# A change to a kernel

A Trainium2 kernel in Tile. Each change is traced through the code before it is run; then its result is given, and at the end why.

## The inputs

From the reference program:

~~~python
D_MODEL = 1024
BATCH = 1
SEQ = 256
DEPTH = 2
CHUNK = 64
N_META = 16
CONV_WIDTH = 31
POOL_WINDOWS = (2, 4, 8, 16)
N_POOL_GROUPS = len(POOL_WINDOWS)
POOL_GROUP = D_MODEL // N_POOL_GROUPS
D_FF = 2816
N_EXPERTS = 8
TOP_K = 2
D_FF_EXPERT = 3584
N_MIX_A = (DEPTH + 1) // 2
N_MIX_B = DEPTH // 2
N_DENSE = (DEPTH + 1) // 2
N_MOE = DEPTH // 2
RMS_EPS = 1e-6
LN_EPS = 1e-5
DEPTH_2 = 1
HEAD_DIM = 64
NSA_HEADS = 8
NSA_KV_GROUPS = 2
NSA_HPG = NSA_HEADS // NSA_KV_GROUPS
NSA_WIDTH = NSA_HEADS * HEAD_DIM
NSA_KV_WIDTH = NSA_KV_GROUPS * HEAD_DIM
CMP_LEN = 32
CMP_STRIDE = 16
CMP_HIDDEN = 2 * HEAD_DIM
SLC_BLOCK = 64
SLC_TOPN = 16
WINDOW = 512
MOBA_HEADS = 8
MOBA_WIDTH = MOBA_HEADS * HEAD_DIM
MOBA_BLOCK = 256
MOBA_TOPK = 3
TOTAL_HEADS = NSA_HEADS + MOBA_HEADS
Q_CHUNK = 32
COL_WIDTHS = (NSA_WIDTH, 6 * NSA_KV_WIDTH, 3 * NSA_HEADS, NSA_WIDTH, 3 * MOBA_WIDTH, MOBA_WIDTH, 2 * D_MODEL)
DEPTH_3 = 1
LRU_W = 256
LRU_BLOCKS = 4
LRU_BLOCK_W = LRU_W // LRU_BLOCKS
def setup_inputs(seed=0):
    out = dict(first_inputs(seed))
    for name, value in second_inputs(seed + 1).items():
        if name != "x":
            out[name + "_2"] = value
    for name, value in third_inputs(seed + 2).items():
        if name != "x":
            out[name + "_3"] = value
    return out
def setup_inputs(seed=0):
    import zlib
    import numpy as np
    out = dict(_drawn_inputs(seed))
    spreads = {}
    factors = {'cmp_pe_k_2': 8.0,
     'norm_mix_g_3': 5.151,
     'lru_ba_3': 26.22,
     'lru_bx_3': 8.0,
     'mlstm_ig_b_3': 64.0,
     'norm_ffn_g_3': 5.549,
     'final_norm_g_3': 7.673}
    for name, (base, spread) in spreads.items():
        noise = np.random.default_rng([zlib.crc32(name.encode()), seed]).standard_normal(out[name].shape)
        drawn = base * np.exp(spread * noise) if base else spread * noise
        out[name] = __import__('jax').numpy.asarray(drawn.astype(out[name].dtype))
    for name, factor in factors.items():
        out[name] = (out[name] * factor).astype(out[name].dtype)
    return out
~~~

## The kernel

This version passes the check below. Parts that the changes do not touch are left out, as marked.

~~~python
from contextlib import ExitStack
import concourse.bass as bass
import concourse.tile as tile
from concourse import mybir
F32 = mybir.dt.float32
F32R = mybir.dt.float32r
I32 = mybir.dt.int32
AF = mybir.ActivationFunctionType
OP = mybir.AluOpType
AX = mybir.AxisListType
PSUM = bass.MemoryType.PSUM
P = 128
D = 1024
KC = D // P
SEQ = 256
NMETA = 16
T0 = SEQ + NMETA
TAPS = 31
FF = 2816
NE = 8
FE = 3584
HD = 64
BIG = 1e30
def f(x):
    return x.bitcast(F32)
class Kit:
    def __init__(self, ctx, tc):
        self.tc, self.nc = tc, tc.nc
        self.rows, self.pre, self.pieces = {}, {}, 2
        self.const = ctx.enter_context(tc.tile_pool(name="const", bufs=1, reuse_waits="tile"))
        self.rawp = ctx.enter_context(tc.tile_pool(name="rawp", bufs=8))
        self.hip = ctx.enter_context(tc.tile_pool(name="hip", bufs=3))
        self.lop = ctx.enter_context(tc.tile_pool(name="lop", bufs=3))
        self.ps = ctx.enter_context(tc.tile_pool(name="ps", bufs=1, space=PSUM))
        nc = self.nc
        jp = self.const.tile([P, P], F32, name="jp")
        nc.gpsimd.iota(jp, pattern=[[1, P]], base=0, channel_multiplier=-1,
                       allow_small_or_imprecise_dtypes=True)
        self.ident = self.const.tile([P, P], F32, name="ident")
        nc.vector.tensor_scalar(self.ident, jp, 0.0, None, op0=OP.is_equal)
        self.identr = self.const.tile([P, P], F32R, name="identr")
        nc.vector.tensor_copy(self.identr, self.ident)
        self.upper = self.const.tile([P, P], F32, name="upper")
        nc.vector.tensor_scalar(self.upper, jp, 0.0, None, op0=OP.is_gt)
        self.jp = jp
        self.slots = self.const.tile([P, 2 * P], F32, name="slots")
        nc.gpsimd.iota(self.slots, pattern=[[1, 2 * P]], base=0, channel_multiplier=0,
                       allow_small_or_imprecise_dtypes=True)
        self.mean_w = self.const.tile([P, P], F32, name="mean_w")
        nc.vector.memset(self.mean_w, 1.0 / D)
        self.ones = self.const.tile([P, P], F32, name="ones")
        nc.vector.memset(self.ones, 1.0)
        self.eps = self.const.tile([P, 2], F32, name="eps")
        nc.vector.memset(self.eps[:, 0:1], 1e-6)
        nc.vector.memset(self.eps[:, 1:2], 1e-5)
    def mm_tile(self, shape, name="mm"):
        return self.ps.tile(shape, F32, tag="mm", name=name, bufs=4)
    def acc_tile(self, shape, name="acc"):
        return self.ps.tile(shape, F32, tag="acc", name=name, bufs=2)
    def tp_tile(self, shape, dt=F32, name="tp"):
        return self.ps.tile(shape, dt, tag="tp", name=name, bufs=2)
    def stream(self, parts, key=None):
        raw = self.pre.pop(key, None) if key is not None else None
        return self.parts_of(self.load(parts) if raw is None else raw)
    def load(self, parts):
        nc = self.nc
        if not isinstance(parts, (list, tuple)):
            parts = [parts]
        a = parts[0].shape[1]
        n = sum(v.shape[2] for v in parts)
        raw = self.rawp.tile([P, a, n], F32, tag="raw", name="raw")
        at = 0
        for v in parts:
            nc.sync.dma_start(raw[:, :, at:at + v.shape[2]], v)
            at += v.shape[2]
        return raw
    def parts_of(self, raw):
        nc = self.nc
        _, a, n = raw.shape
        hi = self.hip.tile([P, a, n], F32R, tag="whi", name="whi")
        lo = self.lop.tile([P, a, n], F32R, tag="wlo", name="wlo")
        step = -(-a // self.pieces)
        for k in range(0, a, step):
            ks = slice(k, min(k + step, a))
            nc.scalar.copy(hi[:, ks, :], raw[:, ks, :])
            nc.vector.tensor_sub(lo[:, ks, :], raw[:, ks, :], f(hi[:, ks, :]))
        return hi, lo
    def mm3(self, out, lhi, llo, rhi, rlo, start, stop):
        mm = self.nc.tensor.matmul
        mm(out, lhi, rhi, start=start, stop=False)
        mm(out, lhi, rlo, start=False, stop=False)
        mm(out, llo, rhi, start=False, stop=stop)
    def split(self, hi, lo, src):
        self.nc.scalar.copy(hi, src)
        self.nc.vector.tensor_sub(lo, src, f(hi))
    def row_bcast(self, pool, vec, name):
        t = pool.tile([P, D], F32, name=name)
        self.nc.gpsimd.dma_start(t, bass.AP(tensor=vec.tensor, offset=vec.offset,
                                            ap=[[0, P], [1, D]]))
        return t
    def load_vectors(self, name, queue, groups):
        nc = self.nc
        R = sum(ap.shape[0] for _, ap in groups)
        vec = self.const.tile([P, KC, R], F32, name=name)
        at = 0
        with self.tc.tile_pool(name=name + "r", bufs=1, reuse_waits="tile") as pool:
            vr = pool.tile([R, D], F32, name=name + "r")
            if any(ap.shape[1] < D for _, ap in groups):
                nc.vector.memset(vr, 0.0)
            for names, ap in groups:
                for k, n in enumerate(names):
                    self.rows[n] = vec, at + k
                queue.dma_start(vr[at:at + ap.shape[0], 0:ap.shape[1]], ap)
                at += ap.shape[0]
            tp = self.tp_tile([P, KC, 64])
            for c in range(KC):
                nc.tensor.transpose(tp[:, c, 0:R], vr[:, c * P:(c + 1) * P], self.ident[0:R, 0:R])
            nc.vector.tensor_copy(vec, tp[:, :, 0:R])
    def v(self, name, c, k=0):
        vec, r = self.rows[name]
        return vec[:, c, r + k:r + k + 1]
    def add_square(self, pool, ss, x, c, tag="sq", bufs=2):
        sq = pool.tile(list(x.shape), F32, tag=tag, name="sq", bufs=bufs)
        self.nc.scalar.activation(sq, x, AF.Square)
        self.nc.tensor.matmul(ss, self.mean_w, sq, start=c == 0, stop=c == KC - 1)
    def rstd(self, pool, r, ss):
        self.nc.scalar.activation(r, ss, AF.Sqrt, bias=self.eps[:, 0:1])
        self.nc.vector.reciprocal(r, r)
    def warm(self, func, after, square=False):
        junk = self.const.tile([1, 2], F32, name="warm", bufs=2)
        src = after[0:1, 0:1]
        if square:
            self.nc.scalar.activation(junk[:, 0:1], src, AF.Square)
            src = junk[:, 0:1]
        self.nc.scalar.activation(junk[:, 1:2], src, func)
    def gain_split(self, hi, lo, src, gain, c):
        g = self.v(gain, c)
        self.nc.scalar.activation(hi, src, AF.Copy, scale=g)
        self.nc.vector.scalar_tensor_tensor(lo, src, g, f(hi), op0=OP.mult, op1=OP.subtract)
    def row_rstd(self, pool, x, name="rr", tag="junk"):
        nc = self.nc
        ss = pool.tile([P, 2], F32, name=name)
        for i in range(2):
            junk = pool.tile([P, D], F32, tag=tag, name="junk")
            nc.scalar.activation(junk, x[:, i, :], AF.Square, accum_out=ss[:, i:i + 1])
        nc.scalar.activation(ss, ss, AF.Sqrt, bias=self.eps[:, 0:1], scale=1.0 / D)
        nc.vector.reciprocal(ss, ss)
        return ss
    def row_norm_turn(self, pool, hi, lo, x, gain, tmp=None):
        nc = self.nc
        r = self.row_rstd(pool, x)
        xn = pool.tile([P, 2, D], F32, name="xnr")
# ... lines 153 to 161 left out
    def proj_cols(self, w, hi, lo, n, evac, width=P):
        whi, wlo = w
        for j in range(whi.shape[2] // width):
            ps = self.mm_tile([P, n])
            s = slice(j * width, (j + 1) * width)
            for k in range(KC):
                self.mm3(ps[0:width], whi[:, k, s], wlo[:, k, s], hi[:, k, :], lo[:, k, :],
                         k == 0, k == KC - 1)
            evac(j, ps)
    def proj_rows(self, ws, hi, lo, evac):
        n = ws[0][0].shape[2]
        ps = [self.mm_tile([P, n], name=f"pr{i}") for i in range(2)]
        done = 0
        for whi, wlo in ws:
# ... lines 176 to 184 left out
    def turn_split(self, hi, lo, src, n):
        for c in range(n):
            tp = self.tp_tile([P, 2 * P])
            for i in range(2):
                self.nc.tensor.transpose(tp[:, i * P:(i + 1) * P], src[:, i, c * P:(c + 1) * P], self.ident)
            self.split(hi[:, c, :], lo[:, c, :], tp)
    def out_rows(self, w, hi, lo, nk, evac):
        ps = [[(self.mm_tile if i else self.acc_tile)([P, 512], name=f"po{i}{h}") for h in range(2)]
              for i in range(2)]
        for k0 in range(0, nk, 2):
            whi, wlo = self.stream(w[:, k0:k0 + 2, :])
            for k in range(2):
                for i in range(2):
                    ts = slice(i * P, (i + 1) * P)
                    for h in range(2):
                        ns = slice(h * 512, (h + 1) * 512)
                        self.mm3(ps[i][h], hi[:, k0 + k, ts], lo[:, k0 + k, ts], whi[:, k, ns],
                                 wlo[:, k, ns], k0 + k == 0, k0 + k == nk - 1)
        for i in range(2):
            for h in range(2):
                evac(i, slice(h * 512, (h + 1) * 512), ps[i][h])
def view(w):
    return w.rearrange("(k p) n -> p k n", p=P)
def first_dense(K, I, xT, r1):
    tc, nc = K.tc, K.nc
    with ExitStack() as s0:
        main = s0.enter_context(tc.tile_pool(name="l0", bufs=1, reuse_waits="tile"))
        uhi = main.tile([P, KC, T0], F32R, name="uhi")
        ulo = main.tile([P, KC, T0], F32R, name="ulo")
        r = main.tile([P, T0], F32, name="r")
        with ExitStack() as s1:
            inp = s1.enter_context(tc.tile_pool(name="inp", bufs=1, reuse_waits="tile"))
            xr = inp.tile([P, 2, D], F32, name="xr")
            mr = inp.tile([NMETA, D], F32, name="mr")
# ... lines 219 to 238 left out
        with tc.tile_pool(name="conv", bufs=1, reuse_waits="tile") as cv:
            conformer(K, I, cv, uhi, ulo, r)
        r = main.tile([P, T0], F32, name="r2")
        with tc.tile_pool(name="ffn0", bufs=1, reuse_waits="tile") as fp:
            ss = K.tp_tile([P, T0], name="ss2")
            W = view(I["conv_w_pw2"][0])
            vhi = fp.tile([P, KC, T0], F32R, name="vhi")
            vlo = fp.tile([P, KC, T0], F32R, name="vlo")
            for t in range(4):
                w = K.stream(W[:, :, t * 256:(t + 1) * 256])
                def ev(j, ps):
                    c = 2 * t + j
                    nc.vector.scalar_tensor_tensor(xT[:, c, :], ps, K.v("b_pw2", c), xT[:, c, :],
                                                   op0=OP.add, op1=OP.add)
                    K.gain_split(vhi[:, c, :], vlo[:, c, :], xT[:, c, :], "ffn0", c)
                    K.add_square(fp, ss, xT[:, c, :], c)
# ... lines 255 to 257 left out
            NF = FF // P
            own = [fp.tile([P, NF - KC, T0], F32R, name=f"h{n}") for n in ("hi", "lo")]
            hhi, hlo = ([o[:, k, :] for k in range(NF - KC)] + [u[:, k, :] for k in range(KC)]
                        for o, u in zip(own, (uhi, ulo)))
            WG, WU = view(I["ffn_w_gate"][0]), view(I["ffn_w_up"][0])
            gate_up_cols(K, fp, lambda t: WG[:, :, t * 256:(t + 1) * 256],
                         lambda t: WU[:, :, t * 256:(t + 1) * 256], vhi, vlo, r, hhi, hlo, T0)
            WD = view(I["ffn_w_down"][0])
# ... lines 266 to 283 left out
def conformer(K, I, cv, uhi, ulo, r):
    nc = K.nc
    y = cv.tile([P, KC, T0], F32, name="y")
    vec, row = K.rows["taps"]
    taps = vec[:, :, row:row + TAPS]
    t_hi = cv.tile([P, KC, TAPS], F32R, name="t_hi")
    t_lo = cv.tile([P, KC, TAPS], F32, name="t_lo")
    nc.scalar.copy(t_hi, taps)
    nc.vector.tensor_sub(t_lo, taps, f(t_hi))
    part7 = cv.tile([P, P], F32, name="part7")
    nc.vector.memset(part7, 1.0 / (7 * P))
    PC = 7
    def conv_vector(c, up):
        def tap(k):
            if k == 0:
                nc.vector.tensor_scalar(y[:, c, :], up[:, 0:T0], K.v("taps", c), K.v("b_dw", c),
                                        op0=OP.mult, op1=OP.add)
            else:
                nc.vector.scalar_tensor_tensor(y[:, c, :], up[:, k:k + T0], K.v("taps", c, k), y[:, c, :],
                                               op0=OP.mult, op1=OP.add)
        return tap
    def conv_tensor(c, h, l, taps=TAPS):
        pc = K.acc_tile([P, T0])
        for k0 in range(0, taps, PC):
            nk = min(PC, taps - k0)
            dh = cv.tile([P, PC, P], F32R, name="dh", bufs=4)
            dl = cv.tile([P, PC, P], F32R, name="dl", bufs=4)
# ... lines 311 to 319 left out
    W = view(I["conv_w_pw1"][0])
    m0 = cv.tile([P, T0], F32, name="m0")
    ups = []
    for t in range(4):
# ... lines 324 to 326 left out
        def ev_g(j, ps):
            sg = cv.tile([P, T0], F32, name="sg", bufs=2)
            nc.vector.tensor_mul(sg, ps, r)
            nc.scalar.activation(sg, sg, AF.Sigmoid, bias=K.v("b_g", 2 * t + j))
            sig[j] = sg
        def ev_a(j, ps):
            up = cv.tile([P, TAPS - 1 + T0], F32, name="up", bufs=7)
            nc.vector.memset(up[:, 0:TAPS - 1], 0.0)
            nc.vector.tensor_mul(up[:, TAPS - 1:], ps, r)
            nc.vector.scalar_tensor_tensor(up[:, TAPS - 1:], up[:, TAPS - 1:], K.v("b_a", 2 * t + j),
                                           sig[j], op0=OP.add, op1=OP.mult)
            h = l = None
            if t >= 2:
                h = cv.tile([P, TAPS - 1 + T0], F32R, name="uh", bufs=4)
                l = cv.tile([P, TAPS - 1 + T0], F32R, name="ul", bufs=4)
                K.split(h, l, up)
            ups.append((up, h, l))
# ... lines 344 to 356 left out
    ps = K.mm_tile([P, T0])
# ... lines 358 to 370 left out
    dm = cv.tile([P, T0], F32, tag="up", name="dm", bufs=7)
    nc.vector.tensor_copy(dm, dp)
    var = cv.tile([P, T0], F32, tag="up", name="var", bufs=7)
# ... lines 374 to 383 left out
def gate_up_cols(K, pool, wg_of, wu_of, uhi, ulo, r, hhi, hlo, n):
    nc = K.nc
    for t in range(FF // 256):
        wg = K.stream(wg_of(t))
        wu = K.stream(wu_of(t))
        sg = {}
        def ev_g(j, ps):
            s = pool.tile([P, n], F32, name="sgl", bufs=2)
            if r is None:
                nc.scalar.activation(s, ps, AF.Silu)
            else:
                nc.vector.tensor_mul(s, ps, r)
                nc.scalar.activation(s, s, AF.Silu)
            sg[j] = s
        def ev_u(j, ps):
            h = pool.tile([P, n], F32, name="hid", bufs=2)
            nc.vector.tensor_mul(h, ps, sg[j])
            if r is not None:
                nc.vector.tensor_mul(h, h, r)
            K.split(hhi[2 * t + j], hlo[2 * t + j], h)
        K.proj_cols(wg, uhi, ulo, n, ev_g)
        K.proj_cols(wu, uhi, ulo, n, ev_u)
def first_pool(K, I, xT, r):
    tc, nc = K.tc, K.nc
    with ExitStack() as s0:
        pp = s0.enter_context(tc.tile_pool(name="pool", bufs=1, reuse_waits="tile"))
        whi, wlo = K.stream(I["pool_w_group"][0].rearrange("g (k p) n -> p (g k) n", p=P))
        hi = pp.tile([P, KC, SEQ], F32R, name="plhi")
        lo = pp.tile([P, KC, SEQ], F32R, name="pllo")
        xg, cur = {}, {}
        for g in (3, 2, 1, 0):
            xg[g] = pp.tile([P, 2, T0], F32, name="xg", bufs=4)
# ... lines 416 to 418 left out
        for g in (3, 2, 1, 0):
# ... lines 420 to 423 left out
            while step < w:
                nxt = pp.tile([P, 2, T0], F32, name=f"pw{g}", bufs=2)
# ... lines 426 to 428 left out
        for g in (1, 0, 2, 3):
            cs = slice(2 * g, 2 * g + 2)
            d = pp.tile([P, 2, SEQ], F32, name="pd", bufs=2)
# ... lines 432 to 443 left out
class Moe:
    def __init__(self, K, I, pool, h3T, row, wr, g, i8, slots):
        self.K, self.I, self.pool, self.row = K, I, pool, row
        tc, nc = K.tc, K.nc
        self.comb = pool.tile([P, 2, NE], F32, name="comb")
        self.slot = pool.tile([P, 2, NE], F32, name="slot")
        self.rms = pool.tile([P, 2], F32, name="rms")
        self.over = pool.tile([1, 1], I32, name="over")
        self.xhi = pool.tile([P, 2, D], F32R, name="xhi")
        self.xlo = pool.tile([P, 2, D], F32R, name="xlo")
        self.iota = slots
        with ExitStack() as s:
            tmp = s.enter_context(tc.tile_pool(name="route", bufs=1, reuse_waits="tile"))
# ... lines 457 to 462 left out
            sq = tmp.tile([P, 2, 2], F32, name="sq")
            for i in range(2):
                for h in range(2):
# ... lines 466 to 471 left out
                    xr = tmp.tile([P, 512], F32, name="xr", bufs=2)
                    nc.gpsimd.tensor_mul(xr, row[:, i, ns], g[:, ns])
                    K.split(self.xhi[:, i, ns], self.xlo[:, i, ns], xr)
            for i in range(2):
                for h in range(2):
                    junk = tmp.tile([P, 512], F32, name="xr", bufs=2)
# ... lines 478 to 483 left out
    def choose(self, tmp, pl, i8):
        K = self.K
        nc = K.nc
        L = tmp.tile([P, 2, NE], F32, name="L")
        nc.vector.tensor_copy(L, pl)
        m = self.pool.tile([P, 2, 2], F32, name="m")
        ix = tmp.tile([P, 2, 2], F32, name="ix")
        oh = [self.pool.tile([P, 2, NE], F32, name=f"oh{k}") for k in range(2)]
        L2 = tmp.tile([P, 2, NE], F32, name="L2")
        t = tmp.tile([P, 2, NE], F32, name="t")
# ... lines 494 to 505 left out
        M = tmp.tile([P, 2, NE], F32, name="M")
# ... lines 507 to 513 left out
        mx = tmp.tile([P, 1], F32, name="mx")
# ... lines 515 to 520 left out
    def combine(self):
        nc, tmp, m, oh = self.K.nc, self.pool, self.m, self.oh
        e = tmp.tile([P, 2, 3], F32, name="e")
        t = tmp.tile([P, 2, NE], F32, name="tc")
# ... lines 525 to 533 left out
    def pair(self, pool, e0, base):
        K = self.K
        nc = K.nc
        sel = pool.tile([P, 2, 2 * P], F32R, name="sel", bufs=1)
        selT = pool.tile([P, 2, SEQ], F32R, name="selT", bufs=2)
        gh = pool.tile([P, KC, 2 * P], F32R, name="gh", bufs=2)
        gl = pool.tile([P, KC, 2 * P], F32R, name="gl", bufs=2)
# ... lines 541 to 553 left out
        rs = pool.tile([P, 2], F32, name="rs", bufs=2)
# ... lines 555 to 565 left out
    def expert(self, pool, e, j, gathered):
        K, I = self.K, self.I
# ... lines 568 to 571 left out
        WG, WU, WD = (view(I[n][0, e]) for n in ("moe_w_gate", "moe_w_up", "moe_w_down"))
        NB = FE // 512
        py = [K.acc_tile([P, 512], name=f"py{h}") for h in range(2)]
        down = None
        def run_down(d):
            b, hh, hl = d
            for q0 in range(0, 4, 2):
                whi, wlo = K.stream(WD[:, 4 * b + q0:4 * b + q0 + 2, :])
                for q in range(2):
                    k = 4 * b + q0 + q
                    qs = slice((q0 + q) * P, (q0 + q + 1) * P)
                    for h in range(2):
                        ns = slice(h * 512, (h + 1) * 512)
                        K.mm3(py[h], hh[:, qs], hl[:, qs], whi[:, q, ns], wlo[:, q, ns],
                              k == 0, k == 4 * NB - 1)
        for b in range(NB):
# ... lines 588 to 597 left out
            sg = pool.tile([P, 512], F32, name="msg", bufs=2)
# ... lines 599 to 606 left out
            hh = pool.tile([P, 512], F32R, name="mhh", bufs=2)
            hl = pool.tile([P, 512], F32R, name="mhl", bufs=2)
# ... lines 609 to 611 left out
        for h in range(2):
            ns = slice(h * 512, (h + 1) * 512)
            yh = pool.tile([P, 512], F32R, name="yh", bufs=1)
            yl = pool.tile([P, 512], F32R, name="yl", bufs=1)
# ... lines 616 to 623 left out
    def run(self, pool, base):
        nxt = self.pair(pool, 0, base)
        if base == 0:
            self.combine()
        for e in range(NE):
            j = e % 2
            if j == 0:
                cur = nxt
            elif e + 1 < NE:
                nxt = self.pair(pool, e + 1, base)
            self.expert(pool, e, j, cur)
def router_weights(K, I, pool):
    nc = K.nc
    wr = pool.tile([P, KC, NE], F32, name="wr")
    nc.scalar.dma_start(wr, view(I["moe_w_router"][0]))
    for c in range(KC):
        nc.vector.tensor_scalar(wr[:, c, :], wr[:, c, :], K.v("ffn1", c), None, op0=OP.mult)
    i8 = pool.tile([P, 2, NE], F32, name="i8")
    nc.gpsimd.iota(i8, pattern=[[0, 2], [1, NE]], base=0, channel_multiplier=0,
                   allow_small_or_imprecise_dtypes=True)
    return wr, K.row_bcast(pool, I["ffn_norm_g"][1], "gffn"), i8
def first_moe(K, I, h3T, row, router, routed, cap=P):
    tc, nc = K.tc, K.nc
    with ExitStack() as s0:
        pool = s0.enter_context(tc.tile_pool(name="moe", bufs=1, reuse_waits="tile"))
        moe = Moe(K, I, pool, h3T, row, *router, K.slots)
        routed()
        with tc.tile_pool(name="moe_a", bufs=1, reuse_waits="tile") as work:
            moe.run(work, 0)
        most = nc.values_load(moe.over[0:1, 0:1], min_val=0, max_val=SEQ)
        with tc.If(most > cap):
            with tc.tile_pool(name="moe_b", bufs=1, reuse_waits="tile") as work:
                moe.run(work, P)
    K.pieces = 2
def first_norm(K, I, row):
    nc = K.nc
    with K.tc.tile_pool(name="fnorm", bufs=1, reuse_waits="tile") as pool:
        g = K.row_bcast(pool, I["final_norm_g"], "gfin")
        r = K.row_rstd(pool, row)
        for i in range(2):
            nc.vector.scalar_tensor_tensor(row[:, i, :], row[:, i, :], r[:, i:i + 1], g,
                                           op0=OP.mult, op1=OP.mult)
def slopes():
    return [float(2.0 ** (-8.0 * i / 16)) for i in range(1, 17)]
def second_block(K, I, x):
    tc, nc = K.tc, K.nc
    W = view(I["w_in_2"][0])
    sl = slopes()
    with ExitStack() as s0:
        b2 = s0.enter_context(tc.tile_pool(name="b2", bufs=1, reuse_waits="tile"))
        uhi = b2.tile([P, KC, SEQ], F32R, tag="big0", name="uhi")
        ulo = b2.tile([P, KC, SEQ], F32R, tag="big1", name="ulo")
# ... lines 676 to 679 left out
        with tc.tile_pool(name="b2n", bufs=1, reuse_waits="tile") as tmp:
            K.row_norm_turn(tmp, uhi, ulo, x, "pre2")
        qa = b2.tile([P, 4, SEQ], F32, tag="f0", name="qa")
# ... lines 683 to 686 left out
        dm = b2.tile([P, 3 * P], F32, name="dm")
# ... lines 688 to 692 left out
        kT = b2.tile([P, 2, SEQ], F32, name="kT")
        vr = b2.tile([P, 2, 2, P], F32, name="vr")
        vtp = s0.enter_context(tc.tile_pool(name="b2v", bufs=1, reuse_waits="tile"))
        for b in range(2):
            w = K.stream(W[:, :, 768 + 256 * b:1024 + 256 * b])
            def ev(j, ps):
                if j == 0:
                    nc.scalar.copy(kT[:, b, :], ps)
                    return
                vt = vtp.tile([P, SEQ], F32, name="vt", bufs=1)
                nc.scalar.copy(vt, ps)
                tp = K.tp_tile([P, 2, P])
                for i in range(2):
                    nc.tensor.transpose(tp[:, i, :], vt[:, i * P:(i + 1) * P], K.ident)
                nc.vector.tensor_copy(vr[:, b], tp)
            K.proj_cols(w, uhi, ulo, SEQ, ev)
        kcT = b2.tile([P, 2, 15], F32, name="kcT")
        vblk = b2.tile([P, 8, HD], F32, name="vblk")
        with tc.tile_pool(name="b2c", bufs=1, reuse_waits="tile") as tmp:
            compress(K, I, W, tmp, uhi, ulo, kcT, vblk)
        gates = b2.tile([P, 2, 24], F32, name="gates")
        with tc.tile_pool(name="b2g", bufs=1, reuse_waits="tile") as tmp:
            def ev_gate(j, ps):
                gt = tmp.tile([24, SEQ], F32, name="gt")
                nc.scalar.activation(gt, ps[0:24], AF.Sigmoid)
                tp = K.tp_tile([P, 2, 24])
                for i in range(2):
                    nc.tensor.transpose(tp[:, i, :], gt[:, i * P:(i + 1) * P], K.ident[0:24, 0:24])
                nc.vector.tensor_copy(gates, tp)
            K.proj_cols(K.stream(W[:, :, 1280:1304]), uhi, ulo, SEQ, ev_gate, width=24)
        qb = b2.tile([P, 4, SEQ], F32, tag="f1", name="qb")
        kb = b2.tile([P, 4, SEQ], F32, tag="f2", name="kb")
        for t in range(4):
            w = K.stream(W[:, :, 1816 + 256 * t:2072 + 256 * t])
            def ev(j, ps):
                if t < 2:
                    nc.scalar.activation(qb[:, 2 * t + j, :], ps, AF.Copy, scale=HD ** -0.5)
                else:
                    nc.scalar.copy(kb[:, 2 * t - 4 + j, :], ps)
            K.proj_cols(w, uhi, ulo, SEQ, ev)
        vb = b2.tile([P, 2, 512], F32, tag="f3", name="vb")
        rows_of(K, W, 2840, uhi, ulo, lambda i, ps: nc.scalar.copy(vb[:, i, :], ps))
        oa = b2.tile([P, 2, 512], F32, tag="oa", name="oa")
        cmp_attention(K, b2, qa, kcT, vblk, gates, oa, sl)
        wk = s0.enter_context(tc.tile_pool(name="b2w", bufs=1, reuse_waits="tile"))
        ob = wk.tile([P, 2, 512], F32, tag="ob", name="ob")
# ... lines 739 to 747 left out
        z = [wk.tile([P, 2, 512], F32, tag=f"z{b}", name=f"z{b}") for b in range(2)]
        rows_of(K, W, 1304, uhi, ulo, lambda i, ps: nc.scalar.activation(z[0][:, i, :], ps, AF.Silu))
        rows_of(K, W, 3352, uhi, ulo, lambda i, ps: nc.scalar.activation(z[1][:, i, :], ps, AF.Silu))
        sg = wk.tile([P, 16, SEQ], F32, name="sgm")
        for t in range(8):
            w = K.stream(W[:, :, 3864 + 256 * t:4120 + 256 * t])
            K.proj_cols(w, uhi, ulo, SEQ,
                        lambda j, ps: nc.scalar.activation(sg[:, 2 * t + j, :], ps, AF.Sigmoid))
        yh, yl = [], []
        for b, o in enumerate((oa, ob)):
            for i in range(2):
                nc.vector.tensor_mul(o[:, i, :], o[:, i, :], z[b][:, i, :])
            yh.append(b2.tile([P, 4, SEQ], F32R, tag=f"f{2 * b}", name=f"yh{b}"))
            yl.append(b2.tile([P, 4, SEQ], F32R, tag=f"f{2 * b + 1}", name=f"yl{b}"))
            K.turn_split(yh[b], yl[b], o, 4)
        mhi = b2.tile([P, KC, SEQ], F32R, tag="big0", name="mhi")
        mlo = b2.tile([P, KC, SEQ], F32R, tag="big1", name="mlo")
        WB = [view(I["w_branch_a_2"][0]), view(I["w_branch_b_2"][0])]
        for t in range(2):
            w = [K.stream(v[:, :, t * 512:(t + 1) * 512]) for v in WB]
            for j in range(4):
                c = 4 * t + j
                s = slice(j * P, (j + 1) * P)
                ps = []
                for b in range(2):
                    ps.append(K.mm_tile([P, SEQ]))
                    for k in range(4):
                        K.mm3(ps[b], w[b][0][:, k, s], w[b][1][:, k, s], yh[b][:, k, :], yl[b][:, k, :],
                              k == 0, k == 3)
                m = [wk.tile([P, SEQ], F32, tag="s", name=f"m{b}", bufs=2) for b in range(2)]
                for b in range(2):
                    nc.vector.tensor_mul(m[b], ps[b], sg[:, 8 * b + c, :])
                nc.vector.tensor_add(m[0], m[0], m[1])
                K.split(mhi[:, c, :], mlo[:, c, :], m[0])
        r = wk.tile([P, 2, D], F32, tag="sgm", name="r")
        g = K.row_bcast(wk, I["norm_post_2"][0], "z0")
        K.out_rows(view(I["w_o_2"][0]), mhi, mlo, KC, lambda i, ns, ps: nc.scalar.copy(r[:, i, ns], ps))
        rs = K.row_rstd(wk, r, "rso", "z1")
        for i in range(2):
# ... lines 787 to 789 left out
def rows_of(K, W, c0, uhi, ulo, evac, n=512):
    step = 2048 // n
    K.proj_rows([K.stream(W[:, k:k + step, c0:c0 + n]) for k in range(0, KC, step)], uhi, ulo, evac)
def compress(K, I, W, tmp, uhi, ulo, kcT, vblk):
    nc = K.nc
    w1 = tmp.tile([P, 32, P], F32, name="w1")
    pe = tmp.tile([32, P], F32, name="pe")
    w2 = tmp.tile([P, 3, HD], F32, name="w2")
# ... lines 798 to 802 left out
    peT = tmp.tile([P, 32], F32, name="peT")
# ... lines 804 to 806 left out
    kv = tmp.tile([P, 2, SEQ], F32, name="kv")
    side = tmp.tile([P, SEQ], F32, name="side")
    def ev(j, ps):
        own = slice(j * HD, (j + 1) * HD)
        other = slice((1 - j) * HD, (2 - j) * HD)
        nc.scalar.copy(kv[own, j, :], ps[own])
        nc.vector.tensor_copy(side[other], ps[other])
        nc.scalar.dma_start(kv[own, 1 - j, :], side[other])
    K.proj_cols(K.stream(W[:, :, 512:768]), uhi, ulo, SEQ, ev)
    blk = tmp.tile([P, 32, 2, 15], F32, name="blk")
    for g in range(2):
        kg = kv[:, g, :]
        src = bass.AP(tensor=kg.tensor, offset=kg.offset, ap=[list(kg.ap[0]), [1, 32], [16, 15]])
        nc.vector.tensor_tensor(blk[:, :, g, :], src, peT[:, :, None].to_broadcast([P, 32, 15]), op=OP.add)
    ph = [K.mm_tile([P, 30], name=f"ph{b}") for b in range(2)]
    for b in range(2):
        bs = slice(b * HD, (b + 1) * HD)
        for l in range(32):
            nc.tensor.matmul(ph[b], w1[bs, l, :], blk[bs, l], start=l == 0, stop=l == 31)
    hk = tmp.tile([P, 30], F32, name="hk")
    hv = tmp.tile([P, 2, 4, 16], F32, name="hv")
    hs = tmp.tile([P, 2, 15], F32, name="hs")
# ... lines 829 to 837 left out
    own = tmp.tile([P, 8, 16], F32, name="own")
# ... lines 839 to 841 left out
    mine = tmp.tile([P, 8], F32, name="mine")
# ... lines 843 to 845 left out
def cmp_attention(K, b2, qa, kcT, vblk, gates, oa, sl):
    nc = K.nc
    with K.tc.tile_pool(name="cmpa", bufs=1, reuse_waits="tile") as tmp:
        dist = tmp.tile([P, 2, 15], F32, name="dist")
        nc.gpsimd.iota(dist, pattern=[[P, 2], [-16, 15]], base=-31, channel_multiplier=1,
                       allow_small_or_imprecise_dtypes=True)
        seen = tmp.tile([P, 2, 15], F32, name="seen")
        nc.vector.tensor_scalar(seen, dist, 0.0, None, op0=OP.is_ge)
        off = tmp.tile([P, 2, 15], F32, name="off")
        nc.vector.tensor_scalar(off, seen, 1.0, BIG, op0=OP.subtract, op1=OP.mult)
        p = tmp.tile([P, 2, 8, 16], F32, name="pc")
        nc.vector.memset(p, 0.0)
        pg = [K.mm_tile([P, 2, 4, 16], name=f"pg{g}") for g in range(2)]
        for h in range(8):
# ... lines 860 to 863 left out
            b = tmp.tile([P, 2, 15], F32, name="bias", bufs=2)
# ... lines 865 to 867 left out
        m = tmp.tile([P, 16], F32, name="mc")
# ... lines 869 to 878 left out
        for i in range(2):
            tp = K.tp_tile([P, P])
            nc.tensor.transpose(tp, p[:, i].rearrange("p h n -> p (h n)"), K.ident)
            pt = tmp.tile([P, P], F32, name="ptc", bufs=2)
# ... lines 883 to 887 left out
def attention(K, b2, dm, head, sl, o, gate, add):
    nc = K.nc
    po = [K.acc_tile([P, 8, HD], name=f"pa{i}") for i in range(2)]
    rs = b2.tile([P, 2, 8], F32, name="rs", bufs=2)
    for h in range(8):
        q, k, v = head(h)
        ps = K.mm_tile([P, 3 * P])
        nc.tensor.matmul(ps[:, 0:P], q[:, 0:P], k[:, 0:P], start=True, stop=True)
        nc.tensor.matmul(ps[:, P:], q[:, P:], k, start=True, stop=True)
        s = b2.tile([P, 3 * P], F32, name="s", bufs=2)
        nc.vector.scalar_tensor_tensor(s, dm, -sl[h], ps, op0=OP.mult, op1=OP.add)
        m = b2.tile([P, 2], F32, name="am", bufs=3)
# ... lines 900 to 906 left out
        pt = b2.tile([P, 3 * P], F32, name="pt", bufs=2)
# ... lines 908 to 915 left out
    for i in range(2):
        ov = o[:, i, :].rearrange("p (h d) -> p h d", h=8)
        c = rs[:, i, :][:, :, None].to_broadcast([P, 8, HD])
        if add:
            t = b2.tile([P, 8, HD], F32, name="ot", bufs=1)
# ... lines 921 to 924 left out
def third_mix(K, I, x):
    tc, nc = K.tc, K.nc
    W = view(I["w_in_3"][0])
    with ExitStack() as s0:
        b3 = s0.enter_context(tc.tile_pool(name="b3", bufs=1, reuse_waits="tile"))
        uhi = b3.tile([P, KC, SEQ], F32R, tag="big0", name="uhi")
        ulo = b3.tile([P, KC, SEQ], F32R, tag="big1", name="ulo")
        with tc.tile_pool(name="b3n", bufs=1, reuse_waits="tile") as tmp:
            K.row_norm_turn(tmp, uhi, ulo, x, "mix3")
        ys = [[b3.tile([P, 2, SEQ], F32R, name=f"y{n}{b}") for n in "hl"] for b in range(3)]
        def cols(c0, n, evac, width=P):
            K.proj_cols(K.stream(W[:, :, c0:c0 + n]), uhi, ulo, SEQ, evac, width)
        wk = s0.enter_context(tc.tile_pool(name="b3w", bufs=1, reuse_waits="tile"))
        causal = wk.tile([P, 3 * P], F32, name="causal")
        nc.vector.memset(causal, BIG)
        strict = wk.tile([P, 3 * P], F32, name="strict")
        nc.vector.memset(strict, BIG)
        for d in (slice(0, P), slice(2 * P, 3 * P)):
            nc.gpsimd.affine_select(out=causal[:, d], in_=causal[:, d], pattern=[[1, P]], base=0,
                                    channel_multiplier=-1, compare_op=OP.is_ge, fill=-BIG)
            nc.gpsimd.affine_select(out=strict[:, d], in_=strict[:, d], pattern=[[1, P]], base=0,
                                    channel_multiplier=-1, compare_op=OP.is_gt, fill=-BIG)
        qk = wk.tile([P, 4, SEQ], F32, tag="q0", name="qk")
        for t in range(2):
            def ev_qk(j, ps):
                c = 2 * t + j
                pad = wk.tile([P, SEQ + 3], F32, name="pad", bufs=2)
                nc.vector.memset(pad[:, 0:3], 0.0)
                nc.scalar.copy(pad[:, 3:], ps)
                conv4(nc, pad, lambda k: K.v("m_conv", c, k), qk[:, c, :])
                nc.scalar.activation(qk[:, c, :], qk[:, c, :], AF.Silu)
            cols(512 + 256 * t, 256, ev_qk)
        nc.vector.tensor_scalar(qk[:, 0:2, :], qk[:, 0:2, :], HD ** -0.5, None, op0=OP.mult)
        gio = [wk.tile([4, SEQ], F32, name=f"g{n}") for n in "if"]
        bif = wk.tile([4, 2], F32, name="bif")
# ... lines 960 to 963 left out
        sqk = wk.tile([P, 4, SEQ], F32, tag="q1", name="sqk")
        for t in range(2):
            cols(1544 + 256 * t, 256,
                 lambda j, ps: nc.scalar.activation(sqk[:, 2 * t + j, :], ps, AF.Copy,
                                                    scale=1.0 if t else HD ** -0.5))
        sv = wk.tile([P, 2, SEQ], F32, name="sv")
        rows_of(K, W, 2056, uhi, ulo, lambda i, ps: nc.scalar.copy(sv[:, i, :], ps), n=256)
        lx = wk.tile([P, 2, SEQ + 3], F32, name="lx")
        nc.vector.memset(lx[:, :, 0:3], 0.0)
        cols(0, 256, lambda j, ps: nc.scalar.copy(lx[:, j, 3:], ps))
        mv = wk.tile([P, 2, 4, HD + 1], F32, name="mv")
        nc.vector.memset(mv[:, :, :, HD:HD + 1], 1.0)
        mo = wk.tile([P, 2, SEQ], F32, name="mo")
        def ev_vo(i, ps):
            nc.scalar.copy(mv[:, i, :, 0:HD], ps[:, 0:SEQ].rearrange("p (h d) -> p h d", h=4))
            nc.scalar.activation(mo[:, i, :], ps[:, SEQ:], AF.Sigmoid)
        rows_of(K, W, 1024, uhi, ulo, ev_vo)
        lg = wk.tile([P, 2, SEQ], F32, name="lg")
        cols(256, 256, lambda j, ps: nc.scalar.activation(lg[:, j, :], ps, AF.Gelu_apprx_tanh))
        stick_breaking(K, wk, strict, sqk, sv, ys[2])
        mlstm(K, wk, causal, qk, gio, mv, mo, ys[1])
        rg_lru(K, I, wk, lx, lg, ys[0])
        sg = {}
        for n, c0, tag in ((16, 0, "sg"), (4, 16, "q1"), (4, 20, "q0")):
            t = wk.tile([P, n, SEQ], F32, tag=tag, name=f"sg{c0}")
            for i in range(n):
                sg[c0 + i] = t[:, i, :]
        for t in range(12):
            cols(2312 + 256 * t, 256,
                 lambda j, ps: nc.scalar.activation(sg[2 * t + j], ps, AF.Sigmoid))
        mhi = b3.tile([P, KC, SEQ], F32R, tag="big0", name="mhi")
        mlo = b3.tile([P, KC, SEQ], F32R, tag="big1", name="mlo")
        w = [K.stream(view(I[n][0])) for n in ("w_out_lru_3", "w_out_mlstm_3", "w_out_sb_3")]
        mp = s0.enter_context(tc.tile_pool(name="b3m", bufs=1, reuse_waits="tile"))
        for c in range(KC):
            s = slice(c * P, (c + 1) * P)
            m = [mp.tile([P, SEQ], F32, name=f"mm{b}", bufs=2) for b in range(2)]
            for b in range(3):
                ps = K.mm_tile([P, SEQ])
                for k in range(2):
                    K.mm3(ps, w[b][0][:, k, s], w[b][1][:, k, s], ys[b][0][:, k, :], ys[b][1][:, k, :],
                          k == 0, k == 1)
                nc.vector.tensor_mul(m[min(b, 1)], ps, sg[8 * b + c])
                if b:
                    nc.vector.tensor_add(m[0], m[0], m[1])
            K.split(mhi[:, c, :], mlo[:, c, :], m[0])
        K.out_rows(view(I["w_o_3"][0]), mhi, mlo, KC,
                   lambda i, ns, ps: nc.vector.tensor_add(x[:, i, ns], x[:, i, ns], ps))
def conv4(nc, src, tap, out):
    nc.vector.tensor_scalar(out, src[:, 0:SEQ], tap(0), None, op0=OP.mult)
    for k in range(1, 4):
        nc.vector.scalar_tensor_tensor(out, src[:, k:k + SEQ], tap(k), out, op0=OP.mult, op1=OP.add)
def softplus(nc, pool, out, x, n, tag):
    p, w = x.shape[0], n
    t = [pool.tile([p, w], F32, name=f"{tag}{i}") for i in range(3)]
    z, s, s2 = t
# ... lines 1020 to 1031 left out
def stick_breaking(K, wk, strict, sqk, sv, y):
    nc = K.nc
    with K.tc.tile_pool(name="stick", bufs=1, reuse_waits="tile") as tmp:
        tri = tmp.tile([P, P], F32, name="tri")
        nc.vector.tensor_scalar(tri, K.jp, 0.0, -1.0, op0=OP.is_le, op1=OP.mult)
        neg = tmp.tile([P, P], F32, name="neg")
        nc.vector.memset(neg, -1.0)
        po = K.acc_tile([P, 2, 4, HD])
        for g in range(2):
            Z = tmp.tile([P, 2, 3 * P], F32, name="Z")
            for j in range(2):
                hs = slice(j * HD, (j + 1) * HD)
                q, k = sqk[hs, g, :], sqk[hs, 2 + g, :]
                ps = K.mm_tile([P, 3 * P])
                nc.tensor.matmul(ps[:, 0:2 * P], k[:, 0:P], q, start=True, stop=True)
                nc.tensor.matmul(ps[:, 2 * P:], k[:, P:], q[:, P:], start=True, stop=True)
                nc.vector.tensor_tensor(Z[:, j, :], ps, strict, op=OP.min)
            sp = tmp.tile([P, 2, 3 * P], F32, name="sp")
            nc.scalar.activation(sp, Z, AF.Abs)
            nc.scalar.activation(sp, sp, AF.Exp, scale=-1.0)
            nc.scalar.activation(sp, sp, AF.Ln, bias=1.0)
            nc.vector.scalar_tensor_tensor(sp, Z, 0.0, sp, op0=OP.max, op1=OP.add)
            ps = K.mm_tile([P, 2, 2 * P])
            nc.tensor.matmul(ps, tri, sp[:, :, 0:2 * P], start=True, stop=False)
            nc.tensor.matmul(ps[:, :, P:], neg, sp[:, :, 2 * P:], start=False, stop=True)
            nc.vector.tensor_add(Z[:, :, 0:2 * P], Z[:, :, 0:2 * P], ps)
            ps = K.mm_tile([P, 2, P])
            nc.tensor.matmul(ps, tri, sp[:, :, 2 * P:], start=True, stop=True)
            nc.vector.tensor_add(Z[:, :, 2 * P:], Z[:, :, 2 * P:], ps)
            nc.scalar.activation(Z, Z, AF.Exp)
            for j in range(2):
                h = 2 * g + j
                hs = slice(h * HD, (h + 1) * HD)
                nc.tensor.matmul(po[:, 0, h, :], Z[:, j, 0:P], sv[:, 0, hs], start=True, stop=True)
                nc.tensor.matmul(po[:, 1, h, :], Z[:, j, P:2 * P], sv[:, 0, hs], start=True, stop=False)
                nc.tensor.matmul(po[:, 1, h, :], Z[:, j, 2 * P:], sv[:, 1, hs], start=False, stop=True)
        hc = tmp.tile([P, 2, SEQ], F32, name="hc")
        nc.scalar.copy(hc, po.rearrange("p i h d -> p i (h d)"))
        K.turn_split(y[0], y[1], hc, 2)
def mlstm(K, wk, causal, qk, gio, mv, mo, y):
    nc = K.nc
    with K.tc.tile_pool(name="mlstm", bufs=1, reuse_waits="tile") as tmp:
        g = {n: tmp.tile([4, SEQ], F32, name=f"ml_{n}") for n in ("lf", "F")}
# ... lines 1075 to 1077 left out
        for n, tag in (("a", "mls0"), ("M", "mls1"), ("en", "mls2")):
            g[n] = tmp.tile([4, SEQ], F32, tag=tag, name=f"ml_{n}")
# ... lines 1080 to 1090 left out
        ae = tmp.tile([P, 2, 2, 4], F32, name="ae")
        nc.vector.tensor_copy(ae, tp)
        po = [K.acc_tile([P, 4, HD + 1], name=f"pm{i}") for i in range(2)]
        pick = tmp.tile([4, 4, P], F32, name="pick")
        nc.vector.tensor_copy(pick, K.ident[0:4, 0:4][:, :, None].to_broadcast([4, 4, P]))
        for h in range(4):
            pm = K.mm_tile([P, SEQ])
            nc.tensor.matmul(pm, pick[:, h, :], g["M"], start=True, stop=True)
            e = tmp.tile([P, 3 * P], F32, name="e", bufs=2)
# ... lines 1100 to 1113 left out
        hb = tmp.tile([P, 2, SEQ], F32, name="hb")
        for i in range(2):
            d = tmp.tile([P, 4], F32, name="den", bufs=2)
# ... lines 1117 to 1126 left out
def rg_lru(K, I, wk, lx, lg, y):
    nc = K.nc
    with K.tc.tile_pool(name="lru", bufs=1, reuse_waits="tile") as tmp:
        gw = tmp.tile([P, 2, 2, P], F32, name="gw")
# ... lines 1131 to 1135 left out
        lam = tmp.tile([P, 2], F32, name="lam")
        vec, r0 = K.rows["lru_lam"]
        nc.vector.tensor_scalar(lam, vec[:, 0:2, r0], -1.0, None, op0=OP.mult)
        cl = tmp.tile([P, 2], F32, name="cl")
        softplus(nc, tmp, cl, lam, 2, "lrs")
        nc.vector.tensor_scalar(cl, cl, -8.0, None, op0=OP.mult)
        xa = tmp.tile([P, 2, SEQ], F32, name="xa")
        for c in range(2):
            conv4(nc, lx[:, c, :], lambda k: K.v("lru_conv", c, k), xa[:, c, :])
        for c in range(2):
            t = {n: tmp.tile([P, SEQ], F32, name=f"lr_{n}", bufs=1) for n in "riav"}
# ... lines 1147 to 1161 left out
def third_ffn(K, I, x, out):
    tc, nc = K.tc, K.nc
    with ExitStack() as s0:
        fp = s0.enter_context(tc.tile_pool(name="ffn3", bufs=1, reuse_waits="tile"))
        uhi = fp.tile([P, KC, SEQ], F32R, name="uhi")
        ulo = fp.tile([P, KC, SEQ], F32R, name="ulo")
        with tc.tile_pool(name="ffn3n", bufs=1, reuse_waits="tile") as tmp:
            K.row_norm_turn(tmp, uhi, ulo, x, "ffn3")
        hp = s0.enter_context(tc.tile_pool(name="ffn3h", bufs=1, reuse_waits="tile"))
        NF = FF // P
        hhi = hp.tile([P, NF, SEQ], F32R, name="hhi")
        hlo = hp.tile([P, NF, SEQ], F32R, name="hlo")
        W = view(I["w_ffn_in_3"][0])
# ... lines 1175 to 1179 left out
    with tc.tile_pool(name="last", bufs=1, reuse_waits="tile") as tmp:
# ... lines 1181 to 1186 left out
def body(tc, I, out):
    with ExitStack() as ctx:
        K = Kit(ctx, tc)
        cols = ctx.enter_context(ExitStack())
        cp = cols.enter_context(tc.tile_pool(name="cols", bufs=1, side="right"))
        xT = cp.tile([P, KC, T0], F32, name="xT")
        r1 = cp.tile([P, T0], F32, name="r1")
        first_dense(K, I, xT, r1)
        cp = cols.enter_context(tc.tile_pool(name="cols2", bufs=1, side="right", reuse_waits="tile"))
        router = router_weights(K, I, cp)
        first_pool(K, I, xT, r1)
        rows = ctx.enter_context(tc.tile_pool(name="rows", bufs=1, reuse_waits="tile"))
        row = rows.tile([P, 2, D], F32, name="row")
# ... lines 1200 to 1204 left out
_INS = (
# ... lines 1206 to 1214 left out
def kernel(**inputs):
# ... lines 1216 to 1219 left out
    arrays, I = {}, {}
    for name in _INS:
        a = np.ascontiguousarray(inputs[name])
        arrays[f"in_{name}_dram"] = a
        I[name] = nc.dram_tensor(f"in_{name}_dram", a.shape, mybir.dt.from_np(a.dtype),
                                 kind="ExternalInput").ap()
    out = nc.dram_tensor("out_0_dram", (1, SEQ, D), F32, kind="ExternalOutput").ap()
# ... lines 1227 to 1231 left out
~~~

## The check

Each version is built for the chip and then run in the instruction-level simulator with its race detector on. The run must end, and the outputs must be finite and agree with the reference within bounds. A version can fail by a data race, a semaphore race, a deadlock, NaN or inf, wrong values, a read of memory that it has not written, or a refusal by the build. The simulator fills memory that was never written with NaN and refuses most reads of bytes that still belong to an earlier tile. Tile gives a tile its slot at its first write; tiles of one tag take their slots in the order in which the code first writes them, while other ready work may be reordered; a deadlock over slots is found when the kernel is built.

## Change 1, to the kernel above

~~~diff
--- before.py
+++ after.py
@@ -28,8 +28,8 @@
         self.tc, self.nc = tc, tc.nc
         self.rows, self.pre, self.pieces = {}, {}, 2
         self.const = ctx.enter_context(tc.tile_pool(name="const", bufs=1, reuse_waits="tile"))
-        self.rawp = ctx.enter_context(tc.tile_pool(name="rawp", bufs=8))
-        self.hip = ctx.enter_context(tc.tile_pool(name="hip", bufs=3))
+        self.rawp = ctx.enter_context(tc.tile_pool(name="rawp", bufs=9))
+        self.hip = ctx.enter_context(tc.tile_pool(name="hip", bufs=2))
         self.lop = ctx.enter_context(tc.tile_pool(name="lop", bufs=3))
         self.ps = ctx.enter_context(tc.tile_pool(name="ps", bufs=1, space=PSUM))
         nc = self.nc
~~~

### Trace

1. The hunk in `Kit.__init__` alters two pool sizes.
   - `rawp` goes from `bufs=8` to `bufs=9`: tag `raw`, written in `load` by `nc.sync.dma_start` and read in `parts_of`.
   - `hip` goes from `bufs=3` to `bufs=2`: tag `whi`, written by `nc.scalar.copy(hi[:, ks, :], ...)`, read by `tensor_sub` and by the matmuls.
   - `lop` stays at 3, and the PSUM tags `mm` (4), `acc` (2) and `tp` (2) are untouched. No shape or index changes.

2. Space. A streamed tile of `[P, 8, 256]` holds 2048 fp32 elements, 8192 bytes per partition. `[P, 4, 512]` and `[P, 2, 1024]` give the same 8192 bytes. `rawp` grows by 8192 and `hip` shrinks by 8192, for a net of 0. No fresh space demand follows.

3. Does a ninth `raw` slot alter correctness? Each raw tile is filled by DMA on the sync queue and read by ScalarE and VectorE in `parts_of`. Tile records these accesses and generates their waits, so a ninth slot only lets one more load run ahead. No slot holder is added that waits for something newer. Closed by the `rawp.tile(... tag="raw")` allocation, which goes through the pool.

4. How many `whi` tiles must be alive at once? Each call to `stream` returns one hi and one lo, and the hi is released only after its last matmul.
   - `proj_cols(K.stream(...))`: one.
   - `gate_up_cols`: `wg`, `wu`, two. The next trip's `wg` can take the old `wg` slot once `K.proj_cols(wg, ...)` is done, which needs nothing from the new trip.
   - `rows_of` with n=512: step = 2048 // 512 = 4, so k = 0, 4, two tiles. With n=256, step 8, one tile.
   - `out_rows`: one per k0, four trips at nk=8; each pair finishes its matmuls before the next is needed.
   - `second_block`, `w = [K.stream(...) for v in WB]`: two, both used in the j loop. At t=1 the new pair waits on matmuls of t=0 that need only the old pair.
   - `expert`: the gate and up streams are in omitted lines, so its count is not formed here. `run_down` alone takes one at a time.
   All the visible ones fit in 2.

5. `third_mix` has a wider list: `w = [K.stream(view(I[n][0])) for n in ("w_out_lru_3", "w_out_mlstm_3", "w_out_sb_3")]`. The loop reads k = 0, 1 and columns up to 1024, so each is `[P, 2, 1024]`. No key is passed, so `stream` goes to `load` and `parts_of`, making three separate `whi` tiles A, B and C. With two slots, A and B take both once earlier holders leave. C's first write, `nc.scalar.copy(hi[:, 0:1, :], ...)`, needs A or B released.

6. Can A be released before C is written? A's readers are `K.mm3(ps, w[b][0][:, k, s], ...)` with b=0, for every c from 0 to 7. The last is at c=7, with s = 896:1024. B's last reader is likewise c=7, b=1. The question is whether those can run ahead of the first use of C at c=0, b=2.

7. The PSUM tiles settle it. Each (c, b) calls `K.mm_tile([P, SEQ])`, tag `mm`, four slots. In order the tiles are (0,0), (0,1), (0,2), (1,0), and so on. The first write of (0,2) is `mm(out, lhi, rhi, start=True)` with `lhi` from C. Tiles of one tag are first written in code order, so (1,0), a reader of A, cannot be written before (0,2). The middle trip c=4 and the last trip c=7 are behind it as well: (7,0) is the 22nd tile of the loop, and (7,1) the 23rd.

8. The cycle is therefore:
   - C's copy waits for a slot of A or B.
   - A's release waits for the matmuls at (7,0), and B's for those at (7,1).
   - Both wait behind the first write of (0,2).
   - (0,2) waits for C's copy.
   Reordering of ready work does not help, because nothing in the ring is ready. The three `wlo` slots and nine `raw` slots do not help either, since hi has its own pool.

9. Remaining places. `hip` is allocated only in `parts_of` among printed lines, and no operand changes engine or dtype. The third list item is reached at build time whatever the data, provided `body` calls `third_mix`. That call is in omitted lines, but `third_mix` has no other evident role.

10. Weighing: the extra raw slot and the space sum are harmless. The three simultaneous hi weights against two slots form a closed wait on every schedule. It should surface while the kernel is being built, before any value is computed. The forecast is a deadlock over the `whi` slots in `third_mix`.

Verdict before the run: it deadlocks (chance of passing: 2 in 100).

### Result

The version deadlocked.

~~~text
DeadlockException: Deadlock detected!
Tile whi_23147 (needed by I-23149, InstTensorCopy from kernel.py::85) is waiting for a slot of tag 'whi' (without tag= or offset=, a tile's tag is its name) of pool 'hip' (bufs=2); all of that tag's slots are held by whi_23131, whi_23139.
Tile raw_23855 (needed by I-23856, InstDMACopy from kernel.py::74) is waiting for a slot of tag 'raw' (without tag= or offset=, a tile's tag is its name) of pool 'rawp' (bufs=9); all of that tag's slots are held by raw_23145, raw_23400, raw_23432, raw_23464, raw_23496, raw_23599, raw_23607, raw_23727, raw_23735.
If the tiles on a line above must be live at the same time, raise bufs= for their tag or give some of them another tag.
  line 1227, in kernel: with tile.TileContext(nc) as tc:
~~~

## Trying a fix

Steps 5 to 8 found it: in `third_mix`, whi_23147 is the third branch weight, while whi_23131 and whi_23139 hold both slots of `hip`. raw_23855 is a knock-on: raw_23145 and eight later loads hold `rawp`. Column blocks that carry all three weights need one `whi`.

~~~diff
--- before.py
+++ after.py
@@ -994,13 +994,15 @@
         mhi = b3.tile([P, KC, SEQ], F32R, tag="big0", name="mhi")
         mlo = b3.tile([P, KC, SEQ], F32R, tag="big1", name="mlo")
-        w = [K.stream(view(I[n][0])) for n in ("w_out_lru_3", "w_out_mlstm_3", "w_out_sb_3")]
+        WO = [view(I[n][0]) for n in ("w_out_lru_3", "w_out_mlstm_3", "w_out_sb_3")]
         mp = s0.enter_context(tc.tile_pool(name="b3m", bufs=1, reuse_waits="tile"))
         for c in range(KC):
-            s = slice(c * P, (c + 1) * P)
+            if c % 2 == 0:
+                whi, wlo = K.stream([v[:, :, c * P:(c + 2) * P] for v in WO])
             m = [mp.tile([P, SEQ], F32, name=f"mm{b}", bufs=2) for b in range(2)]
             for b in range(3):
                 ps = K.mm_tile([P, SEQ])
+                s = slice((2 * b + c % 2) * P, (2 * b + c % 2 + 1) * P)
                 for k in range(2):
-                    K.mm3(ps, w[b][0][:, k, s], w[b][1][:, k, s], ys[b][0][:, k, :], ys[b][1][:, k, :],
+                    K.mm3(ps, whi[:, k, s], wlo[:, k, s], ys[b][0][:, k, :], ys[b][1][:, k, :],
                           k == 0, k == 1)
                 nc.vector.tensor_mul(m[min(b, 1)], ps, sg[8 * b + c])
~~~

Four streams of `[P, 2, 768]` replace three of `[P, 2, 1024]`. Each tile serves two values of `c` and is then free, so two `whi` slots suffice. At 6144 bytes it fits the 8192-byte slot, and both pool sizes of the change stay. `load` already joins parts by columns, and block `2 * b + c % 2` picks the same weights. A second deadlock in left-out lines of the last feed-forward is the remaining risk, and a small one. Chance of passing: 92 in 100.

The patched version passed the check.

The run confirms that the build finds an order for the whole kernel with `rawp` at 9 and `hip` at 2, and that the outputs agree; the patched version was not run on a chip. The patch cures the fault and keeps both lines of the change. It gives up holding all three weights before the loop: from the third column block on, a `whi` copy waits for an earlier block's matmuls. Restoring `hip` to 3 is another place to mend, at 8192 more bytes per partition; no run shown here tests whether that fits beside `rawp` at 9.

## Why change 1 failed

The deciding rule, stated with the check, is that tiles of one tag are first written in code order: no `mm` tile that ends the use of a held weight can be first written before the tile that needs the missing weight. Before the change, `hip` with `bufs=3` gave each of the three listed weights its own slot, so the same list passed.

On a chip. The build stops while the instructions are being ordered, so no program exists and nothing reaches a chip.

The trace in hindsight. The forecast was right, by the right cause, and steps 5 to 8 decided it.

Step 9 rested on omitted lines of `body` for the call of `third_mix`, and step 5's `0:1` slice on `pieces` being 2 there. The message bears out the call, and the cycle does not depend on the value of `pieces`. Step 4 left `expert` uncounted. The patched version passes with `hip` still at 2, so `expert` and the other users of `whi` can be ordered with two slots, and no second deadlock was hidden behind the first.

To carry over. When a change lowers `bufs` of a pool, find every place that keeps several tiles of one of its tags live together, such as the list of `stream` calls here. Then check whether the last readers of the tiles that hold the slots are forced to come after the first use of the tile that gets none.
